# A change to a kernel

A Trainium2 kernel in Tile for eight cores. Each change is traced through the code before it is run; then its result is given, and at the end why.

## The inputs

From the reference program:

~~~python
D_MODEL = 1024
BATCH = 1
SEQ = 1024
DEPTH = 1
HEAD_DIM = 64
NSA_HEADS = 8
NSA_KV_HEADS = 2
NSA_GROUP = NSA_HEADS // NSA_KV_HEADS
CMP_BLOCK = 32
CMP_STRIDE = 16
CMP_HIDDEN = 256
SLC_BLOCK = 64
N_SELECT = 16
WINDOW = 512
NSA_Q_BLOCK = 64
N_BRANCH = 3
CONV_CHANNELS = 256
CONV_WIDTH = 31
GLA_HEADS = 4
GLA_KEY_DIM = 128
GLA_VALUE_DIM = 256
GLA_GATE_RANK = 16
GLA_TAU = 16.0
GLA_CHUNK = 64
REL_BUCKETS = 32
REL_MAX_DIST = 128
D_FF = -(-8 * D_MODEL // (3 * 256)) * 256
PLE_DIM = 256
EPS = 1e-6
NEG = -1e30
BIG = 1e30
D_MIX = NSA_HEADS * HEAD_DIM + CONV_CHANNELS + GLA_VALUE_DIM
IN_SPLITS = (
    NSA_HEADS * HEAD_DIM,
    NSA_KV_HEADS * HEAD_DIM, NSA_KV_HEADS * HEAD_DIM,
    NSA_KV_HEADS * HEAD_DIM, NSA_KV_HEADS * HEAD_DIM,
    NSA_KV_HEADS * HEAD_DIM, NSA_KV_HEADS * HEAD_DIM,
    NSA_HEADS * N_BRANCH,
    2 * CONV_CHANNELS,
    GLA_KEY_DIM, GLA_KEY_DIM, GLA_VALUE_DIM,
    GLA_GATE_RANK,
    GLA_VALUE_DIM,
)
D_IN = sum(IN_SPLITS)
~~~

The reference program's inputs, by name, type and shape, before any split over the cores:

~~~text
x: bfloat16 [1, 1024, 1024]
p: bfloat16 [1, 1, 1024, 256]
rel_bias: bfloat16 [32, 8]
mix_norm_g: bfloat16 [1, 1024]
w_in: bfloat16 [1, 1024, 2600]
w_out: bfloat16 [1, 1024, 1024]
cmp_pos_k: bfloat16 [1, 32, 64]
cmp_w1_k: bfloat16 [1, 2048, 256]
cmp_b1_k: bfloat16 [1, 256]
cmp_w2_k: bfloat16 [1, 256, 64]
cmp_pos_v: bfloat16 [1, 32, 64]
cmp_w1_v: bfloat16 [1, 2048, 256]
cmp_b1_v: bfloat16 [1, 256]
cmp_w2_v: bfloat16 [1, 256, 64]
conv_w: bfloat16 [1, 31, 256]
conv_b: bfloat16 [1, 256]
conv_ln_g: bfloat16 [1, 256]
conv_ln_b: bfloat16 [1, 256]
gla_w_alpha: bfloat16 [1, 16, 128]
gla_b_alpha: bfloat16 [1, 128]
gla_norm_g: bfloat16 [1, 256]
ffn_norm_g: bfloat16 [1, 1024]
ffn_w_gate: bfloat16 [1, 1024, 2816]
ffn_w_up: bfloat16 [1, 1024, 2816]
ffn_w_down: bfloat16 [1, 2816, 1024]
ple_norm_g: bfloat16 [1, 1024]
ple_w_gate: bfloat16 [1, 1024, 1024]
ple_w_proj: bfloat16 [1, 256, 1024]
final_norm_g: bfloat16 [1024]
~~~

## The kernel

This version passes the check below. Parts that the changes do not touch are left out, as marked.

~~~python
import math
import numpy as np
import ml_dtypes
import concourse.bass as bass
import concourse.tile as tile
from concourse import mybir
BF = mybir.dt.bfloat16
F32 = mybir.dt.float32
ACT = mybir.ActivationFunctionType
OP = mybir.AluOpType
AX = mybir.AxisListType
ALL8 = ("core_a", "core_b", "hbm")
GROUPS = [list(range(8))]
EPS = 1e-6
NEG = -1e30
from contextlib import ExitStack
NW = 10
# ... lines 18 to 33 left out
def _consts():
    bf = ml_dtypes.bfloat16
    i = np.arange(128)
    ident = (i[:, None] == i[None, :]).astype(np.float32)
    j128 = (i[:, None] + i[None, :] == 127).astype(np.float32)
    j63 = (i[:, None] + i[None, :] == 62).astype(np.float32)
    wk = np.where(i[None, :] >= i[:, None], NEG, 0.0)
# ... lines 41 to 43 left out
    cb = np.concatenate([ident, j128, j63, wk, wq, tri], axis=1).astype(bf)
# ... lines 45 to 48 left out
    oh = np.zeros((33, 2048), np.float32)
    oh[b, np.arange(2048)] += 1.0
    oh[31, :] -= 1.0
    oh[:, d < 0] = 0.0
    oh[32, d < 0] = NEG
    ind = np.zeros((3, 2, 1024), np.float32)
    ind[0, 0] = 1.0
    ind[1, 1] = 1.0
    ind[2, 0, 0:63] = 1.0
    return cb, cf, oh.astype(bf), ind.astype(bf)
def kernel(tc, ins, outs):
    nc = tc.nc
    V, S, P, T, Y = nc.vector, nc.scalar, nc.gpsimd, nc.tensor, nc.sync
    cb_np, cf_np, oh_np, ind_np = _consts()
    cb_d = nc.inline_tensor(cb_np, name="c_bf")
    cf_d = nc.inline_tensor(cf_np, name="c_f32")
    oh_d = nc.inline_tensor(oh_np, name="c_oh")
    ind_d = nc.inline_tensor(ind_np, name="c_ind")
    w3 = ins["w_in"][0].rearrange("(k p) c -> p k c", p=128)
    out = outs[0]
    vtab = nc.dram_tensor("vtab", [2048], BF)
    es = ExitStack()
    es.enter_context(tc.manual_schedule())
# ... lines 72 to 84 stand in the diff
        t = wts.tile(shape, BF, tag="w", bufs=NW, name=name)
        Y.dma_start(out=t[:], in_=src)
        return t
    def colsrc(nm, c0, n):
        return ins[nm][0].rearrange("(k p) c -> p k c", p=128)[:, :, c0:c0 + n]
# ... lines 90 to 96 stand in the diff
    Y.dma_start(out=xown[:], in_=ins["x"][0])
    vecA = main.tile([128, 128], BF, name="vecA")
# ... lines 99 to 105 stand in the diff
    def bcast(eng, nm, n, src):
        t = main.tile([128, n], BF, name="bc_" + nm)
        eng.dma_start(out=t[:], in_=src.to_broadcast([128, n]))
        return t
    sqk = wts.tile([64, 8, 3, 128], BF, tag="w", bufs=NW, name="sqk")
# ... lines 111 to 116 stand in the diff
    V.memset(rel[:], 1.0)
    P.dma_start(out=rel[0:32, :], in_=ins["rel_bias"][:, :])
    oh = wk.tile([33, 2048], BF, tag="xf", bufs=3, name="oh")
    P.dma_start(out=oh[:], in_=oh_d[:, :])
    P.dma_start(out=vecs[64:126, :], in_=ins["conv_w"][0].rearrange("l (h c) -> (l h) c", h=2))
    scr = nc.dram_tensor("scr", [8, 64], BF)
    gates_n = [0]
    def gate_on(ap):
        Y.dma_start(out=scr[gates_n[0]:gates_n[0] + 1, 0:ap.shape[-1]], in_=ap)
        gates_n[0] += 1
    mhalf = main.tile([128, 8], F32, name="mhalf")
    V.memset(mhalf[:], -0.5)
    pidp = P.partition_id()
    def rstd_of(sumsq, n, scale, w=1):
        t = wk.tile([128, w], F32, tag="rs%d" % w, bufs=4, name="rs")
        V.tensor_scalar(t[:], sumsq, scale, EPS, OP.mult, OP.add)
        r = wk.tile([128, w], F32, tag="rr%d" % w, bufs=4, name="rr")
        P.tensor_tensor(r[:], t[:], mhalf[:, 0:w], OP.pow)
        return r
    KV = at_.tile([128, 2, 8, 128], BF, name="KV")
    QK = at_.tile([128, 3, 8, 128], BF, name="QK")
    Vsw = at_.tile([128, 8, 134], BF, name="Vsw")
    HR = at_.tile([64, 8, 64], BF, name="HR")
    GA = at_.tile([128, 8, 65], F32, name="GA")
    HH = at_.tile([128, 9, 2, 32], BF, name="HH")
    RN = main.tile([128, 8, 64], BF, name="RN")
    Z = at_.tile([128, 8, 128], BF, name="Z")
    Zc = at_.tile([128, 3, 128], BF, name="Zc")
    Vc = at_.tile([128, 65], BF, name="Vc")
    gvz = at_.tile([128, 2, 256], BF, name="gvz")
    qtz = at_.tile([128, 4, 128], BF, name="qtz")
    Sz = at_.tile([128, 2, 256], BF, name="Sz")
    kca = at_.tile([128, 128], BF, name="kca")
    V.memset(HH[:, 0, :, :], 0.0)
    col_cm = tc.collective(
        replica_groups=GROUPS, sems=7,
        shared_outs=[KV[:], QK[0:64], Vsw[:], HR[:], GA[:], HH[:, 1:9], RN[:]])
    col = col_cm.__enter__()
    sems = list(col.sems)
    def xch(k, o, i, acquire, **kw):
        inc = col.remote_dma_broadcast_einops(o, i, remote_sem=sems[k], **kw)
        col.wait_inc(sems[k], inc, acquire=[acquire])
    hn = wk.tile([128, 1024], BF, tag="hn", bufs=2, name="hn")
    junk = wk.tile([128, 1024], BF, tag="junk", bufs=1, name="junk")
    ss = wk.tile([128, 1], F32, tag="ss", bufs=4, name="ss")
    S.activation(junk[:], xown[:], ACT.Square, accum_out=ss[:])
    r0 = rstd_of(ss[:], 1, 1.0 / 1024)
    V.tensor_scalar(hn[:], xown[:], r0[:], None, OP.mult)
    P.dma_start(out=vecs[32:64, 0:64], in_=ins["cmp_pos_k"][0])
    P.dma_start(out=vecs[32:64, 64:128], in_=ins["cmp_pos_v"][0])
    P.dma_start(out=vecs[0:1, 0:32], in_=ins["cmp_b1_k"][0:1, :])
    P.dma_start(out=vecs[0:1, 32:64], in_=ins["cmp_b1_v"][0:1, :])
    P.dma_start(out=vecs[8:16, :], in_=ins["ffn_norm_g"][0].rearrange("(a b) -> a b", b=128))
    P.dma_start(out=vecs[16:24, :], in_=ins["ple_norm_g"][0].rearrange("(a b) -> a b", b=128))
    WB = at_.tile([128, 32, 64], BF, name="WB")
    V.memset(WB[0:64, :, 32:64], 0.0)
    V.memset(WB[64:128, :, 0:32], 0.0)
# ... lines 174 to 231 stand in the diff
    P.dma_start(out=cf[:], in_=cf_d[:, :])
# ... lines 233 to 296 stand in the diff
    wo = [None, None]
    def ldo(c):
        wo[c] = wload(colsrc("w_out", c * 512, 512), [128, 8, 512], "wout%d" % c)
    pown = main.tile([128, 256], BF, name="pown")
    wpp = [None]
    def ldp():
        wpp[0] = wload(ins["ple_w_proj"][0].rearrange("(k p) c -> p k c", p=128), [128, 2, 1024], "wpp")
    fg, fu, fd, wpg = [None] * 6, [None] * 6, [None] * 6, [None] * 2
    def ldg(c, ld=wload):
        n = 512 if c < 5 else 256
        fg[c] = ld(colsrc("ffn_w_gate", c * 512, n), [128, 8, n], "fg%d" % c)
    def ldu(c, ld=wload):
        n = 512 if c < 5 else 256
        fu[c] = ld(colsrc("ffn_w_up", c * 512, n), [128, 8, n], "fu%d" % c)
# ... lines 311 to 326 stand in the diff
    hx = wk.tile([64, 2, 63], F32, tag="hx", name="hx")
    V.tensor_scalar(hx[:], phv, hb[:], 0.5, OP.add, OP.mult)
    he = wk.tile([64, 2, 63], F32, tag="he", name="he")
    S.activation(he[:], hx[:], ACT.Tanh)
    for g in range(2):
# ... lines 332 to 337 stand in the diff
    cvb = bcast(P, "cvb", 256, ins["conv_b"][0:1, :])
    P.dma_start(out=pown[:], in_=ins["p"][0, 0])
    fing = bcast(P, "fing", 1024, ins["final_norm_g"].rearrange("(a b) -> a b", a=1))
    gate_on(shd[0:1, 7, :])
# ... lines 342 to 352 stand in the diff
    kd = at_.tile([128, 128], BF, name="kd")
# ... lines 354 to 378 stand in the diff
            mm(ptk[:, 0:384], xT[:, k, :], C3[:, k, 128:512], k == 0, k == 7)
        S.copy(gv[:], ptk[:, 128:384])
        S.copy(gkt[:], ptk[:, 0:128])
        P.tensor_copy(gvz[0:64, 0, :], gv[0:64, :])
        P.tensor_copy(gvz[64:128, 1, :], gv[64:128, :])
    def gla1d():
        pcu = bank(name="pcu")
        mm(pcu[:, 0:128], la[:], cf[:, 0:128], True, True)
        mm(pcu[:, 128:256], cf[:, 128:256], la[:], True, True)
        S.activation(ekd[:], pcu[:, 128:256], ACT.Exp)
# ... lines 389 to 404 stand in the diff
        P.tensor_tensor(kt[:], gqk[:, 128:256], enb[:], OP.mult)
        for h in range(4):
            P.tensor_copy(qtz[h * 32:h * 32 + 32, h, :], qt[h * 32:h * 32 + 32, :])
    grg = main.tile([128, 256], F32, name="grg")
    def gla_gate():
        pgr = bank(name="pgr")
        for k in range(8):
            mm(pgr[:, 0:256], xT[:, k, :], C4[:, k, 16:272], k == 0, k == 7)
        e = wk.tile([128, 256], F32, tag="ge", name="ge")
        S.activation(e[:], pgr[:, 0:256], ACT.Tanh, scale=0.5)
        V.scalar_tensor_tensor(e[:], e[:], 1.0, pgr[:, 0:256], OP.add, OP.mult)
        P.tensor_scalar(e[:], e[:], 0.5, None, OP.mult)
        P.tensor_tensor(grg[:], e[:], glag[:], OP.mult)
    ysm = main.tile([128, 512], BF, name="ysm")
    ycv, ygl = ysm[:, 0:256], ysm[:, 256:512]
    Sx = at_.tile([128, 8, 64], F32, name="Sx")
    def gla_scan():
        P.memset(Sx[:, 0, :], 0.0)
        for n in range(7):
            P.tensor_scalar(Sx[:, n + 1, :], Sx[:, n, :], GA[:, n, 64:65], None, OP.mult)
            P.tensor_tensor(Sx[:, n + 1, :], Sx[:, n + 1, :], GA[:, n, 0:64], OP.add)
# ... lines 426 to 432 stand in the diff
    aT = at_.tile([128, 4, 128], BF, name="aT")
    def gla2a():
        pa = bank(name="pa")
        mm(pa[:], kt[:], qtz[:].rearrange("p a b -> p (a b)"), True, True)
        V.tensor_tensor(aT[:], pa[:].rearrange("p (a b) -> p a b", a=4), TRI.unsqueeze(1).to_broadcast([128, 4, 128]), OP.mult)
    def gla2b():
        po = bank(name="pogla")
        for c in range(2):
            mm(po[c * 64:c * 64 + 64, 0:256], qt[:, c * 64:c * 64 + 64], Sz[:, c, :], True, False, True)
        for h in range(4):
            mm(po[:, h * 64:h * 64 + 64], aT[:, h, :], gv[:, h * 64:h * 64 + 64], False, h == 3, True)
        o2 = wk.tile([128, 256], F32, tag="o2", bufs=1, name="o2")
        S.copy(o2[:], po[:, 0:256])
        osq = wk.tile([128, 256], F32, tag="osq", bufs=1, name="osq")
        P.tensor_tensor(osq[:], o2[:], o2[:], OP.mult)
        P.tensor_tensor(o2[:], o2[:], grg[:], OP.mult)
        G["o"] = (o2, osq)
    def gla2c():
        o2, osq = G["o"]
        oss = main.tile([128, 4], F32, name="oss")
        V.tensor_reduce(oss[:], osq[:].rearrange("p (a b) -> p a b", a=4), AX.X, OP.add)
        orr = rstd_of(oss[:], 4, 1.0 / 64, w=4)
        P.tensor_tensor(ygl.rearrange("p (a b) -> p a b", a=4), o2[:].rearrange("p (a b) -> p a b", a=4),
                        orr[:].unsqueeze(2).to_broadcast([128, 4, 64]), OP.mult)
    hT = main.tile([128, 2, 160], BF, name="hTc")
    def conv1():
        pc = bank(name="pconv")
        for b in range(4):
            proj(pc[:, b * 128:(b + 1) * 128], C5, b * 128)
        e = wk.tile([128, 256], F32, tag="ge", name="ce")
        S.activation(e[:], pc[:, 256:512], ACT.Tanh, scale=0.5)
        V.scalar_tensor_tensor(hT[:, :, 32:160], e[:].rearrange("p (a b) -> p a b", a=2), 1.0,
                               pc[:, 0:256].rearrange("p (a b) -> p a b", a=2), OP.add, OP.mult)
        xch(5, HH[:, 1:9], hT[:, :, 128:160], HH[:, 1:9], repeat="R p h t -> S p R h t")
        gate_on(hT[0:1, 1, 128:160])
        ldp()
        ldg(0)
        ldu(0)
# ... lines 471 to 479 stand in the diff
            mm(pcv[:, h2 * 128:(h2 + 1) * 128], hT[:, h2, 2 + l:130 + l], DG[h2][:, l, :], l == 0, l == 30)
        if h2 == 0:
            return
        ldd(1)
        ldg(2)
        cy = main.tile([128, 256], F32, name="cy")
        V.tensor_tensor(cy[:], pcv[:, 0:256], cvb[:], OP.add)
        bst = main.tile([128, 6], F32, name="bst")
        V.bn_stats(bst[:], cy[:])
        mv = main.tile([128, 2], F32, name="mv")
        V.bn_aggr(mv[:], bst[:])
        cr = rstd_of(mv[:, 1:2], 1, 1.0)
        G["cv"] = (cy, mv, cr)
    def conv3():
        cy, mv, cr = G["cv"]
        P.tensor_scalar(cy[:], cy[:], mv[:, 0:1], cr[:], OP.subtract, OP.mult)
        P.tensor_tensor(cy[:], cy[:], lng[:], OP.mult)
        P.tensor_tensor(cy[:], cy[:], lnb[:], OP.add)
        P.tensor_scalar(cy[:], cy[:], 0.5, None, OP.mult)
    def conv4():
        cy, mv, cr = G["cv"]
        e2 = wk.tile([128, 256], F32, tag="ge", name="ge2")
        S.activation(e2[:], cy[:], ACT.Tanh)
        P.tensor_scalar(e2[:], e2[:], 1.0, None, OP.add)
        P.tensor_tensor(ycv, e2[:], cy[:], OP.mult)
    gate = Vsw[:, :, 130:133]
    sn = main.tile([128, 8, 64], BF, name="sn")
    Q = [QK[:, b, :, :].rearrange("p a b -> p (a b)") for b in range(3)]
    qa, KA = Q[0], (None, Q[1], Q[2])
    def cmp_kv():
        pk = bank(name="pkc")
        for r in range(8):
            mm(pk[0:64, 0:63], W2[:, r, 0, :], HR[:, r, 0:63], r == 0, r == 7)
        for r in range(8):
            mm(pk[0:63, 64:128], HR[:, r, 0:63], W2[:, r, 1, :], r == 0, r == 7)
        V.tensor_copy(kca[0:64, 0:63], pk[0:64, 0:63])
        S.copy(Vc[0:63, 0:64], pk[0:63, 64:128])
    def cmp_max():
        pc = bank(name="pc1")
        for i in range(8):
            o = pc[:, i * 64:i * 64 + 63]
            mm(o, qa[:, i * 128:(i + 1) * 128], kca[:, 0:63], True, False, True)
            mm(o, HC[:, i * 128:(i + 1) * 128], J63[:, 0:63], False, True, True)
        pcv_ = pc[:].rearrange("p (a b) -> p a b", a=8)
        V.tensor_reduce(Zc[:, :, 96:97], pcv_[:, 5:8, 0:63], AX.X, OP.max, negate=True)
        V.tensor_reduce(Z[:, 0:5, 96:97], pcv_[:, 0:5, 0:63], AX.X, OP.max, negate=True)
        V.tensor_scalar(Z[:, 0, 96:97], Z[:, 0, 96:97], 1e20, None, OP.min)
    def cmp_row():
        pz = bank(name="pzc")
        for a in range(3):
            mm(pz[:, a * 128:a * 128 + 128], Zc[:, a, :], ident, True, True, True)
        V.tensor_copy(qa[96:97, 640:1024], pz[96:97, 0:384])
    def pass1(i, br):
# ... lines 533 to 536 left out
        pq = big("pq")
        for b0 in range(0, n, 512):
            b1 = min(n, b0 + 512)
            adds = []
            for j in range(j0, i + 1):
                o = (j - j0) * 128
                if b0 <= o < b1:
# ... lines 544 to 547 left out
                    elif br == 2 and j == i - 4:
                        adds.append((o, ident, WQ))
            mm(pq[:, b0:b1], qi, ka[:, j0 * 128 + b0:j0 * 128 + b1], True, not adds, True)
            for t, (o, l, r) in enumerate(adds):
                mm(pq[:, o:o + 128], l, r, False, t == len(adds) - 1, True)
        V.tensor_reduce(Z[:, i, 63 + br:64 + br], pq[:, 0:n], AX.X, OP.max, negate=True)
    opair = [None]
    def maxrow(i):
        pz = bank(name="pz")
        mm(pz[:, 0:128], Z[:, i, :], ident, True, True)
# ... lines 558 to 562 left out
    def chunk(bl, ex, c):
        part = bl[c * 4:c * 4 + 4]
        pT = bank(name="pT", tag="p2")
        for t, (i, br, j) in enumerate(part):
            qi = qa[:, i * 128:(i + 1) * 128]
            o = pT[:, t * 128:(t + 1) * 128]
            add = None
            if br == 0:
                add = (J63, HC[:, i * 128:(i + 1) * 128])
                mm(o, kca[:], qi, True, False, True)
            else:
                if j == i:
                    add = (J128, HT[:, 0:128])
                elif j == i - 1:
                    add = (J128, HT[:, 128:256])
                elif br == 2 and j == i - 4:
                    add = (ident, WK)
                mm(o, KA[br][:, j * 128:(j + 1) * 128], qi, True, add is None, True)
            if add:
                mm(o, add[0], add[1], False, True, True)
        n = len(part) * 128
        S.activation(ex[:, c * 512:c * 512 + n], pT[:, 0:n], ACT.Exp)
    def pvc(bl, ex, ts):
        for t in ts:
            if t >= len(bl):
                continue
            i, br, j = bl[t]
            po = opair[0][:, (i % 2) * 195:(i % 2) * 195 + 195]
            rhs = Vc[:] if br == 0 else Vsw[:, j, (br - 1) * 65:br * 65]
            mm(po[:, br * 65:br * 65 + 65], ex[:, t * 128:(t + 1) * 128], rhs, False, br == 0, True)
    def combine(i0):
        pair = opair[0][:, 0:390].rearrange("p (a b c) -> p a b c", a=2, b=3)
        dn = wk.tile([128, 2, 3], F32, tag="dn", name="dn")
        V.tensor_scalar(dn[:], pair[:, :, :, 64:65].rearrange("p a b c -> p a (b c)"), 1e-30, None, OP.max)
        V.reciprocal(dn[:], dn[:])
        V.tensor_tensor(dn[:], dn[:], gate[:, i0:i0 + 2, :], OP.mult)
# ... lines 599 to 625 stand in the diff
            pass1(7 - n // 2, 1 + n % 2)
    for n in range(4):
        p1(n)
        if n == 2:
            maxrow(7)
    maxrow(6)
    cmpl = [(7, 0, 0), (6, 0, 0), (5, 0, 0)]
    exc = at_.tile([128, 384], BF, name="exc")
    for i in range(7, -1, -1):
        bl = blocks(i)
        ex = at_.tile([128, 13 * 128], BF, tag="ex", bufs=2, name="ex")
        nch = (len(bl) + 3) // 4
        if i == 5:
            chunk(cmpl, exc, 0)
            pvc(cmpl, exc, (0, 1))
            combine(6)
        for c in range(max(nch, 2)):
            if c < nch:
                chunk(bl, ex, c)
            if c < 2:
# ... lines 646 to 651 stand in the diff
            if 0 < c <= nch:
                pvc(bl, ex, range(c * 4 - 4, c * 4))
        if i > 1:
            maxrow(i - 2)
        if max(nch, 2) == nch:
            pvc(bl, ex, range(nch * 4 - 4, len(bl)))
        if i == 5:
            pvc(cmpl, exc, (2,))
        if i % 2 == 0 and i < 6:
            combine(i)
    xch(6, RN[:], sn[:], RN[:], rearrange="R p S f -> S p R f")
    col_cm.__exit__(None, None, None)
    at_cm.__exit__(None, None, None)
    late = es.enter_context(tc.tile_pool(name="late", bufs=1, reuse_waits="tile"))
    def lload(src, shape, name):
        t = late.tile(shape, BF, tag="l", bufs=NL, name=name)
        Y.dma_start(out=t[:], in_=src)
        return t
    gate_on(RN[0:1, 7, :])
    ldu(2, lload)
    ldd(2, lload)
    ldg(3, lload)
    ldu(3, lload)
    ldd(3, lload)
    ldg(4)
    ldu(4)
    ldd(4)
    ldg(5)
    ldu(5)
    ldd(5)
# ... lines 682 to 697 stand in the diff
    V.tensor_copy(yT[:, 0:4, :], pty[:, 0:512].rearrange("p (a b) -> p a b", a=4))
    x1 = wk.tile([128, 1024], F32, tag="xf", bufs=3, name="x1")
    junk2 = wk.tile([128, 1024], BF, tag="junk", bufs=1, name="junk2")
    def sumsq(x, c, ss):
        sl = slice(c * 512, c * 512 + 512)
        S.activation(junk2[:, sl], x[:, sl], ACT.Square, accum_out=ss[:, c:c + 1])
    def rstd2(ss):
        t = wk.tile([128, 2], F32, tag="rs2", bufs=2, name="rs2")
        V.tensor_scalar(t[:, 0:1], ss[:, 0:1], 1.0 / 1024, EPS, OP.mult, OP.add)
        V.scalar_tensor_tensor(t[:, 1:2], ss[:, 1:2], 1.0 / 1024, t[:, 0:1], OP.mult, OP.add)
        r = wk.tile([128, 1], F32, tag="rr1", bufs=4, name="rr")
        P.tensor_tensor(r[:], t[:, 1:2], mhalf[:, 0:1], OP.pow)
        return r
    ssx = main.tile([128, 6], F32, name="ssx")
# ... lines 712 to 719 stand in the diff
    h1 = wk.tile([128, 1024], BF, tag="hn", bufs=2, name="h1")
# ... lines 721 to 738 stand in the diff
        for f in range(nb):
            kk = c * 4 + f
            for hf in range(2):
                mm(pd[hf][:], at[:, f * 128:(f + 1) * 128], fd[c][:, f, hf * 512:(hf + 1) * 512], kk == 0, kk == 21)
    at = gateup(0)
    for c in range(1, 7):
        at2 = gateup(c) if c < 6 else None
        down(c - 1, at)
        at = at2
    col = es.enter_context(tc.collective(replica_groups=GROUPS, sems=2, shared_outs=[evr[0][:], evr[1][:]]))
    sems = list(col.sems)
    x2 = wk.tile([128, 1024], F32, tag="xf", bufs=3, name="x2")
    x2b = wk.tile([128, 1024], BF, tag="hn", bufs=2, name="x2b")
    for c in range(2):
        sl = slice(c * 512, c * 512 + 512)
        V.tensor_tensor(x2[:, sl], pd[c][:], x1[:, sl], OP.add)
        S.copy(x2b[:, sl], x2[:, sl])
    warm(6)
    x2T = transp(x2b, cols[:, 16:24], "x2T")
    for c in range(2):
        sumsq(x2, c, ssx[:, 2:4])
# ... lines 760 to 774 stand in the diff
        V.tensor_tensor(x3g[:, sl], x3[:, sl], fing[:, sl], OP.mult)
    r3 = rstd2(ssx[:, 4:6])
    fin = wk.tile([128, 1024], BF, tag="hn", bufs=2, name="fin")
    ov = out[0].rearrange("(r p) f -> p r f", r=8)
    for c in range(2):
        sl = slice(c * 512, c * 512 + 512)
        if c == 0:
            V.tensor_scalar(fin[:, sl], x3g[:, sl], r3[:], None, OP.mult)
        else:
            S.activation(fin[:, sl], x3g[:, sl], ACT.Copy, scale=r3[:])
        inc = col.remote_dma_broadcast_einops(evr[c][:], fin[:, sl], remote_sem=sems[c], repeat="R p f -> S p R f")
        col.wait_inc(sems[c], inc, acquire=[evr[c][:]])
    for c in range(2):
        Y.dma_start(out=ov[:, :, c * 512:c * 512 + 512], in_=evr[c][:])
    es.close()
~~~

## The check

Each version is built for the chip and then run in the instruction-level simulator with its race detector on. The run must end, and the outputs must be finite and agree with the reference within bounds. A version can fail by a data race, a semaphore race, a deadlock, NaN or inf, wrong values, a read of memory that it has not written, or a refusal by the build. The simulator fills memory that was never written with NaN and refuses most reads of bytes that still belong to an earlier tile. Tile gives a tile its slot at its first write; tiles of one tag take their slots in the order in which the code first writes them, while other ready work may be reordered; a deadlock over slots is found when the kernel is built.

## Change 1, to the kernel above

~~~diff
--- before.py
+++ after.py
@@ -72,13 +72,20 @@
     main = es.enter_context(tc.tile_pool(name="main", bufs=1))
     wk = es.enter_context(tc.tile_pool(name="wk", bufs=2))
     wts = es.enter_context(tc.tile_pool(name="wts", bufs=1))
-    ps = es.enter_context(tc.tile_pool(name="ps", bufs=2, space=bass.MemoryType.PSUM))
+    psn = [tc.tile_pool(name="psA", bufs=8, space=bass.MemoryType.PSUM)]
+    psp = [psn[0].__enter__()]
+    def next_psum(name, last=False):
+        psn[0].__exit__(None, None, None)
+        psn[0] = tc.tile_pool(name=name, bufs=8, space=bass.MemoryType.PSUM, reuse_waits="tile")
+        psp[0] = es.enter_context(psn[0]) if last else psn[0].__enter__()
     at_cm = tc.tile_pool(name="attn", bufs=1)
     at_ = at_cm.__enter__()
     def bank(dt=F32, n=512, name=None, tag="bk"):
-        return ps.tile([128, n], dt, tag=tag, bufs=2 if tag == "p2" else 1, name=name or "pst")
+        return psp[0].tile([128, n], dt, tag=tag, bufs=2 if tag == "p2" else 1, name=name or "pst")
+    def sbank(dt=F32, n=512, name=None):
+        return psp[0].tile([128, n], dt, tag="b", bufs=8, name=name or "pst")
     def big(name):
-        return ps.tile([128, 1024], F32, tag="bb", bufs=2, name=name)
+        return psp[0].tile([128, 1024], F32, tag="bb", bufs=2, name=name)
     def mm(o, l, r, st, sp, skip=False):
         T.matmul(o, l, r, start=st, stop=sp, skip_group_check=skip)
     def wload(src, shape, name):
@@ -90,7 +97,7 @@
     zw = main.tile([128, 512], BF, name="zw")
     V.memset(zw[:], 0.0)
     def warm(n):
-        pw = bank(name="pw", tag="p2")
+        pw = sbank(name="pw")
         for _ in range(n):
             mm(pw[:], zw[:, 0:128], zw[:], True, True, True)
     xown = main.tile([128, 1024], BF, name="xown")
@@ -99,7 +106,7 @@
     V.memset(vecA[:], 0.0)
     S.dma_start(out=vecA[0:8, :], in_=ins["mix_norm_g"][0].rearrange("(a b) -> a b", b=128))
     cb = main.tile([128, 768], BF, name="cb")
-    S.dma_start(out=cb[:], in_=cb_d[:, :])
+    Y.dma_start(out=cb[:], in_=cb_d[:, :])
     ident, J128, J63 = cb[:, 0:128], cb[:, 128:256], cb[:, 256:384]
     WK, WQ, TRI = cb[:, 384:512], cb[:, 512:640], cb[:, 640:768]
     ident = cb[:, 0:128]
@@ -111,6 +118,8 @@
     C0 = wload(w3[:, :, 512:896], [128, 8, 384], "C0")
     C1 = wload(w3[:, :, 896:1304], [128, 8, 408], "C1")
     C2 = wload(w3[:, :, 0:512], [128, 8, 512], "C2")
+    wga = main.tile([128, 8, 16], BF, name="wga")
+    S.dma_start(out=wga[:], in_=w3[:, :, 2328:2344])
     vecs = main.tile([128, 128], BF, name="vecs")
     V.memset(vecs[:], 0.0)
     rel = main.tile([33, 1], BF, name="rel")
@@ -174,58 +183,70 @@
     P.dma_start(out=WB[0:64, :, 0:32], in_=ins["cmp_w1_k"][0].rearrange("(l d) h -> d l h", d=64))
     P.dma_start(out=WB[64:128, :, 32:64], in_=ins["cmp_w1_v"][0].rearrange("(l d) h -> d l h", d=64))
     def transp(h, gcols, name):
-        p_ = bank(BF, n=1024, name="pt_" + name, tag="p2")
+        pa_ = sbank(BF, n=1024, name="pta_" + name)
+        pb_ = sbank(BF, n=1024, name="ptb_" + name)
         for k in range(8):
-            T.transpose(p_[:, k * 128:(k + 1) * 128], h[:, k * 128:(k + 1) * 128], ident)
+            o = pa_[:, k * 128:(k + 1) * 128] if k < 5 else pb_[:, (k - 5) * 128:(k - 4) * 128]
+            T.transpose(o, h[:, k * 128:(k + 1) * 128], ident)
         o = wk.tile([128, 8, 128], BF, tag="hT", bufs=2, name=name)
-        V.tensor_tensor(o[:, 0:5, :], p_[:, 0:640].rearrange("p (a b) -> p a b", a=5),
+        V.tensor_tensor(o[:, 0:5, :], pa_[:, 0:640].rearrange("p (a b) -> p a b", a=5),
                         gcols[:, 0:5].unsqueeze(2).to_broadcast([128, 5, 128]), OP.mult)
         for k in range(5, 8):
-            S.activation(o[:, k, :], p_[:, k * 128:(k + 1) * 128], ACT.Copy, scale=gcols[:, k:k + 1])
+            S.activation(o[:, k, :], pb_[:, (k - 5) * 128:(k - 4) * 128], ACT.Copy, scale=gcols[:, k:k + 1])
         return o
     warm(13)
-    pt = bank(BF, name="pt_vecA")
+    pt = sbank(BF, name="pt_vecA")
     T.transpose(pt[:, 0:128], vecA[:], ident)
     colA = main.tile([128, 8], F32, name="colA")
     V.tensor_copy(colA[:], pt[:, 0:8])
     xT = transp(hn, colA[:], "xT")
-    V.memset(kca[:], 0.0)
+    warm(2)
+    zb = zw[64:128, :].unsqueeze(1)
+    for b in range(3):
+        S.activation(QK[64:128, b, :, :].rearrange("p a b -> p (a b)").rearrange("p (a b) -> p a b", a=2),
+                     zb.to_broadcast([64, 2, 512]), ACT.Copy)
+    V.tensor_copy(kca[:], zw[:, 0:128])
     V.memset(kca[96:97, 0:63], 1.0)
-    V.memset(Z[:], 0.0)
-    V.memset(Zc[:], 0.0)
-    V.memset(Vc[:], 0.0)
-    V.memset(Vc[0:63, 64:65], 1.0)
-    V.memset(gvz[:], 0.0)
-    V.memset(qtz[:], 0.0)
-    V.memset(Sz[:], 0.0)
-    pt = bank(BF, name="pt_vec")
-    T.transpose(pt[:, 0:128], vecs[:], ident)
-    cols = main.tile([128, 128], F32, name="cols")
-    V.tensor_copy(cols[:], pt[:, 0:128])
-    posT = main.tile([128, 32], BF, name="posT")
-    V.tensor_copy(posT[:], cols[:, 32:64])
+    V.tensor_copy(Zc[:].rearrange("p a b -> p (a b)"), zw[:, 0:384])
     C3 = wts.tile([128, 8, 512], BF, tag="w", bufs=NW, name="C3")
     C4 = wts.tile([128, 8, 272], BF, tag="w", bufs=NW, name="C4")
     C5 = wts.tile([128, 8, 512], BF, tag="w", bufs=NW, name="C5")
     DG = [wts.tile([128, 31, 128], BF, tag="w", bufs=NW, name="DG%d" % c) for c in range(2)]
-    def build_dg(a, b):
+    cols = main.tile([128, 128], F32, name="cols")
+    posT = main.tile([128, 32], BF, name="posT")
+    def build_dg(a, b, eng):
         for t in range(a, b):
             c = cols[:, 64 + (t % 31) * 2 + t // 31:65 + (t % 31) * 2 + t // 31]
-            V.tensor_scalar(DG[t // 31][:, t % 31, :], ident, c, 0.5, OP.mult, OP.mult)
+            if eng is S:
+                S.activation(DG[t // 31][:, t % 31, :], ident, ACT.Copy, scale=c)
+            else:
+                eng.tensor_scalar(DG[t // 31][:, t % 31, :], ident, c, None, OP.mult)
+    skv = at_.tile([128, 2, 128], BF, name="skv")
+    sv = at_.tile([128, 8, 134], BF, name="sv")
+    def proj(o, w, c0):
+        for k in range(8):
+            mm(o, w[:, k, c0:c0 + o.shape[0]], xT[:, k, :], k == 0, k == 7)
+    pk = [sbank(name="pkv%d" % t) for t in range(2)]
+    for t in range(2):
+        proj(pk[t][:, 0:128], C0, t * 128)
+    V.tensor_copy(skv[0:64, 0, :], pk[0][0:64, 0:128])
+    S.copy(skv[64:128, 0, :], pk[1][0:64, 0:128])
+    V.tensor_copy(skv[0:64, 1, :], pk[0][64:128, 0:128])
+    S.copy(skv[64:128, 1, :], pk[1][64:128, 0:128])
+    xch(0, KV[:], skv[:], KV[:], repeat="R p g t -> S p g R t")
     vrow = wk.tile([1, 2048], BF, tag="xf", bufs=3, name="vrow")
-    for c in range(2):
-        pv = big("pv")
-        for h in range(2):
-            mm(pv[0:1, h * 512:h * 512 + 512], rel[:], oh[:, c * 1024 + h * 512:c * 1024 + h * 512 + 512], True, True)
-        if c == 0:
-            S.copy(vrow[:, c * 1024:(c + 1) * 1024], pv[0:1, :])
+    for c in range(4):
+        pv = sbank(name="pv")
+        mm(pv[0:1, :], rel[:], oh[:, c * 512:c * 512 + 512], True, True)
+        if c % 2 == 0:
+            S.copy(vrow[:, c * 512:(c + 1) * 512], pv[0:1, :])
         else:
-            V.tensor_copy(vrow[:, c * 1024:(c + 1) * 1024], pv[0:1, :])
+            V.tensor_copy(vrow[:, c * 512:(c + 1) * 512], pv[0:1, :])
     S.dma_start(out=vtab[:].rearrange("(a b) -> a b", a=1), in_=vrow[:])
     HT = at_.tile([128, 256], BF, name="HT")
     HC = at_.tile([128, 1024], BF, name="HC")
     vt = vtab[:]
-    V.memset(HC[:], 0.0)
+    V.tensor_copy(HC[:].rearrange("p (a b) -> p a b", a=2), zw[:].unsqueeze(1).to_broadcast([128, 2, 512]))
     Y.dma_start(out=HT[:], in_=bass.AP(tensor=vt.tensor, offset=896, ap=[[1, 128], [1, 256]]))
     Y.dma_start(out=HC[0:63, :], in_=bass.AP(tensor=vt.tensor, offset=0, ap=[[16, 63], [1, 1024]]))
     cf = main.tile([128, 256], F32, name="cf")
@@ -233,64 +254,71 @@
     walpha = main.tile([16, 128], BF, name="walpha")
     P.dma_start(out=walpha[:], in_=ins["gla_w_alpha"][0])
     balpha = bcast(P, "balpha", 128, ins["gla_b_alpha"][0:1, :])
+    pt = sbank(BF, name="pt_vec")
+    T.transpose(pt[:, 0:128], vecs[:], ident)
+    V.tensor_copy(cols[:], pt[:, 0:128])
+    V.tensor_copy(posT[:], cols[:, 32:64])
+    V.tensor_scalar(cols[:, 64:126], cols[:, 64:126], 0.5, None, OP.mult)
+    pks, pkw = sbank(name="pks"), sbank(name="pkw")
+    proj(pks[:, 0:128], C0, 256)
+    proj(pkw[:, 0:128], C1, 128)
+    V.memset(sv[:, :, 64:65], 1.0)
+    V.memset(sv[:, :, 129:130], 1.0)
+    V.memset(sv[:, :, 133:134], 0.0)
+    for g in range(2):
+        V.tensor_copy(sqk[:, g * 4:g * 4 + 4, 1, :], pks[g * 64:g * 64 + 64, 0:128].unsqueeze(1).to_broadcast([64, 4, 128]))
+        S.copy(sqk[:, g * 4:g * 4 + 4, 2, :], pkw[g * 64:g * 64 + 64, 0:128].unsqueeze(1).to_broadcast([64, 4, 128]))
+    pvs, pvw = sbank(name="pvs"), sbank(name="pvw")
+    for k in range(8):
+        mm(pvs[:, 0:128], xT[:, k, :], C1[:, k, 0:128], k == 0, k == 7)
+    for k in range(8):
+        mm(pvw[:, 0:152], xT[:, k, :], C1[:, k, 256:408], k == 0, k == 7)
+    pga = sbank(name="pga")
+    gaT = main.tile([16, 128], BF, name="gaT")
+    proj(pga[0:16, 0:128], wga, 0)
+    eg = wk.tile([128, 24], F32, tag="eg", name="eg")
+    S.activation(eg[:], pvw[:, 128:152], ACT.Tanh, scale=0.5)
+    for g in range(2):
+        V.tensor_copy(sv[:, g * 4:g * 4 + 4, 0:64], pvs[:, g * 64:g * 64 + 64].unsqueeze(1).to_broadcast([128, 4, 64]))
+        S.copy(sv[:, g * 4:g * 4 + 4, 65:129], pvw[:, g * 64:g * 64 + 64].unsqueeze(1).to_broadcast([128, 4, 64]))
+    V.tensor_copy(gaT[:], pga[0:16, 0:128])
+    V.tensor_scalar(sv[:, :, 130:133], eg[:].rearrange("p (a b) -> p a b", a=8), 0.5, 0.5, OP.mult, OP.add)
+    pla = sbank(name="pla")
+    mm(pla[:, 0:128], gaT[:], walpha[:], True, True)
+    xa = at_.tile([128, 128], F32, name="xa")
+    ab = at_.tile([128, 128], F32, name="ab")
+    la = at_.tile([128, 128], F32, name="la")
+    V.tensor_tensor(xa[:], pla[:, 0:128], balpha[:], OP.add)
+    V.scalar_tensor_tensor(ab[:], xa[:], -1.0, xa[:], OP.mult, OP.min)
+    build_dg(0, 10, V)
+    pq = [sbank(name="pq%d" % t) for t in range(2)]
+    for b in range(4):
+        proj(pq[b // 2][:, (b % 2) * 128:(b % 2) * 128 + 128], C2, b * 128)
+    for t in range(2):
+        p3 = pq[t][:, 0:256].rearrange("p (a b) -> p a b", a=2)
+        for o in range(2):
+            dst, src = sqk[:, 4 * t + o:4 * t + o + 3:2, 0, :], p3[o * 64:o * 64 + 64]
+            if t == 0:
+                V.tensor_scalar(dst, src, 0.125, None, OP.mult)
+            else:
+                S.activation(dst, src, ACT.Copy, scale=0.125)
+    xch(1, QK[0:64], sqk[:], QK[0:64], rearrange="R p S b t -> S p b R t")
+    xch(2, Vsw[:], sv[:], Vsw[:], rearrange="R p S f -> S p R f")
+    S.activation(ab[:], ab[:], ACT.Exp)
+    S.activation(ab[:], ab[:], ACT.Ln, bias=1.0)
+    V.scalar_tensor_tensor(la[:], xa[:], 0.0, ab[:], OP.min, OP.subtract)
+    V.memset(QK[64:65, 1, :, :], 1.0)
+    V.memset(QK[64:66, 2, :, :], 1.0)
+    V.tensor_copy(QK[64:65, 2, :, :].rearrange("p a b -> p (a b)").rearrange("p (a b) -> p a b", a=2),
+                  zw[64:65, :].unsqueeze(1).to_broadcast([1, 2, 512]))
+    V.tensor_copy(Z[:].rearrange("p a b -> p (a b)").rearrange("p (a b) -> p a b", a=2), zw[:].unsqueeze(1).to_broadcast([128, 2, 512]))
+    V.memset(Vc[:], 0.0)
+    V.memset(Vc[0:63, 64:65], 1.0)
     W2 = at_.tile([64, 8, 2, 64], BF, name="W2")
     V.memset(W2[0:32, :, 1, :], 0.0)
     V.memset(W2[32:64, :, 0, :], 0.0)
     P.dma_start(out=W2[0:32, :, 0, :], in_=ins["cmp_w2_k"][0].rearrange("(r j) d -> j r d", j=32))
     P.dma_start(out=W2[32:64, :, 1, :], in_=ins["cmp_w2_v"][0].rearrange("(r j) d -> j r d", j=32))
-    skv = at_.tile([128, 2, 128], BF, name="skv")
-    sv = at_.tile([128, 8, 134], BF, name="sv")
-    V.memset(sv[:], 1.0)
-    def proj(o, w, c0):
-        for k in range(8):
-            mm(o, w[:, k, c0:c0 + o.shape[0]], xT[:, k, :], k == 0, k == 7)
-    pk = bank(name="pkv")
-    proj(pk[:, 0:128], C0, 0)
-    proj(pk[:, 128:256], C0, 128)
-    pkv = pk[:, 0:256].rearrange("p (a b) -> p a b", a=2)
-    V.tensor_copy(skv[0:64, 0, :], pkv[0:64, 0, :])
-    S.copy(skv[64:128, 1, :], pkv[64:128, 1, :])
-    V.tensor_copy(skv[0:64, 1, :], pkv[64:128, 0, :])
-    S.copy(skv[64:128, 0, :], pkv[0:64, 1, :])
-    xch(0, KV[:], skv[:], KV[:], repeat="R p g t -> S p g R t")
-    V.memset(QK[64:128], 0.0)
-    V.memset(QK[64:65, 1, :, :], 1.0)
-    V.memset(QK[64:66, 2, :, :], 1.0)
-    V.memset(QK[64:65, 2, :, :], 0.0)
-    build_dg(0, 14)
-    pk = bank(name="pksw", tag="p2")
-    proj(pk[:, 0:128], C0, 256)
-    proj(pk[:, 128:256], C1, 128)
-    for g in range(2):
-        src = pk[g * 64:g * 64 + 64, 0:256].rearrange("p (a b) -> p a b", a=2).unsqueeze(1).to_broadcast([64, 4, 2, 128])
-        if g == 0:
-            S.copy(sqk[:, 0:4, 1:3, :], src)
-        else:
-            V.tensor_copy(sqk[:, 4:8, 1:3, :], src)
-    pv = bank(name="pvsw", tag="p2")
-    for k in range(8):
-        mm(pv[:, 0:128], xT[:, k, :], C1[:, k, 0:128], k == 0, k == 7)
-    for k in range(8):
-        mm(pv[:, 128:280], xT[:, k, :], C1[:, k, 256:408], k == 0, k == 7)
-    eg = wk.tile([128, 24], F32, tag="eg", name="eg")
-    S.activation(eg[:], pv[:, 256:280], ACT.Tanh, scale=0.5)
-    for g in range(2):
-        src = pv[:, 0:256].rearrange("p (t g d) -> p t g d", t=2, g=2)[:, :, g, :].unsqueeze(1).to_broadcast([128, 4, 2, 64])
-        dst = sv[:, g * 4:g * 4 + 4, 0:130].rearrange("p s (t d) -> p s t d", t=2)[:, :, :, 0:64]
-        if g == 0:
-            S.copy(dst, src)
-        else:
-            V.tensor_copy(dst, src)
-    V.tensor_scalar(sv[:, :, 130:133], eg[:].rearrange("p (a b) -> p a b", a=8), 0.5, 0.5, OP.mult, OP.add)
-    build_dg(14, 26)
-    pq = bank(name="pq", tag="po")
-    for b in range(4):
-        proj(pq[:, b * 128:(b + 1) * 128], C2, b * 128)
-    pq3 = pq[:].rearrange("p (a b) -> p a b", a=4)
-    S.activation(sqk[:, 0:8:2, 0, :], pq3[0:64], ACT.Copy, scale=0.125)
-    V.tensor_scalar(sqk[:, 1:8:2, 0, :], pq3[64:128], 0.125, None, OP.mult)
-    xch(1, QK[0:64], sqk[:], QK[0:64], rearrange="R p S b t -> S p b R t")
-    xch(2, Vsw[:], sv[:], Vsw[:], rearrange="R p S f -> S p R f")
     gate_on(sqk[0:1, 7, 0, 0:64])
     Y.dma_start(out=C3[:], in_=w3[:, :, 1816:2328])
     Y.dma_start(out=C4[:], in_=w3[:, :, 2328:2600])
@@ -311,16 +339,17 @@
     def ldd(c, ld=wload):
         n = 4 if c < 5 else 2
         fd[c] = ld(ins["ffn_w_down"][0].rearrange("(k p) c -> p k c", p=128)[:, c * 4:c * 4 + n, :], [128, n, 1024], "fd%d" % c)
-    build_dg(26, 62)
-    pb = bank(name="pbias")
+    pb = sbank(name="pbias")
     for l in range(32):
         mm(pb[0:64, 0:1], WB[:, l, :], posT[:, l:l + 1], l == 0, l == 31)
     hb = main.tile([64, 1], F32, name="hb")
     V.tensor_tensor(hb[:], pb[0:64, 0:1], cols[0:64, 0:1], OP.add)
+    build_dg(10, 24, V)
+    build_dg(31, 49, S)
     shd = at_.tile([64, 8, 64], BF, name="shd")
-    V.memset(shd[:], 0.0)
+    V.memset(shd[:, :, 63:64], 0.0)
     KVf = KV[:].rearrange("p g a b -> p g (a b)")
-    ph = bank(name="phid", tag="p2")
+    ph = sbank(name="phid")
     phv = ph[0:64, 0:126].rearrange("p (g n) -> p g n", g=2)
     for l in range(32):
         mm(phv, WB[:, l, :], KVf[:, :, l:l + 993:16], l == 0, l == 31)
@@ -332,6 +361,8 @@
         V.scalar_tensor_tensor(shd[:, g * 4:g * 4 + 4, 0:63], he[:, g, :].unsqueeze(1).to_broadcast([64, 4, 63]), 1.0,
                                hx[:, g, :].unsqueeze(1).to_broadcast([64, 4, 63]), OP.add, OP.mult)
     xch(3, HR[:], shd[:], HR[:], rearrange="R p S f -> S p R f")
+    build_dg(24, 31, P)
+    build_dg(49, 62, P)
     glag = bcast(P, "glag", 256, ins["gla_norm_g"][0:1, :])
     lng = bcast(P, "lng", 256, ins["conv_ln_g"][0:1, :])
     lnb = bcast(P, "lnb", 256, ins["conv_ln_b"][0:1, :])
@@ -342,11 +373,13 @@
     Y.dma_start(out=C5[:], in_=w3[:, :, 1304:1816])
     ldo(0)
     ldo(1)
+    for t in (gvz, qtz, Sz):
+        S.activation(t[:].rearrange("p a b -> p (a b)"), zw[:], ACT.Copy)
+    next_psum("psB")
     G = {}
     gqk = at_.tile([128, 256], F32, name="gqk")
     gv = at_.tile([128, 256], BF, name="gv")
     gkt = at_.tile([128, 128], F32, name="gkt")
-    la = at_.tile([128, 128], F32, name="la")
     eb = at_.tile([128, 128], F32, name="eb")
     enb = at_.tile([128, 128], F32, name="enb")
     ekd = at_.tile([128, 128], F32, name="ekd")
@@ -354,25 +387,11 @@
     qt = at_.tile([128, 128], BF, name="qt")
     kt = at_.tile([128, 128], BF, name="kt")
     sg_ = at_.tile([128, 65], F32, name="sgla")
-    gaT = at_.tile([16, 128], BF, name="gaT")
-    def gla1a():
-        pga = bank(name="pga")
-        proj(pga[0:16, 0:128], C4, 0)
-        S.copy(gaT[:], pga[0:16, 0:128])
-    xa = at_.tile([128, 128], F32, name="xa")
-    ab = at_.tile([128, 128], F32, name="ab")
     def gla1b():
         pfm = bank(name="pfm")
         proj(pfm[:, 0:128], C3, 0)
         proj(pfm[:, 128:256], C3, 128)
-        mm(pfm[:, 256:384], gaT[:], walpha[:], True, True)
-        V.tensor_tensor(xa[:], pfm[:, 256:384], balpha[:], OP.add)
         S.copy(gqk[:], pfm[:, 0:256])
-        V.scalar_tensor_tensor(ab[:], xa[:], -1.0, xa[:], OP.mult, OP.min)
-    def gla1b2():
-        S.activation(ab[:], ab[:], ACT.Exp)
-        S.activation(ab[:], ab[:], ACT.Ln, bias=1.0)
-        V.scalar_tensor_tensor(la[:], xa[:], 0.0, ab[:], OP.min, OP.subtract)
     def gla1c():
         ptk = bank(name="ptk")
         for k in range(8):
@@ -389,16 +408,17 @@
         S.activation(eb[:], pcu[:, 0:128], ACT.Exp)
         S.activation(enb[:], pcu[:, 0:128], ACT.Exp, scale=-1.0)
         P.tensor_tensor(kd[:], gkt[:], ekd[:], OP.mult)
-    U0 = at_.tile([128, 64], F32, name="U0")
+    U01 = at_.tile([128, 2, 64], F32, name="U01")
+    U0 = U01[:, 0, :]
     def gla1e():
         pU = bank(name="pU")
         mm(pU[:], kd[:], gvz[:].rearrange("p a b -> p (a b)"), True, True)
         for h in range(4):
             r = slice(h * 32, h * 32 + 32)
-            c = slice(h * 64, h * 64 + 64)
-            S.copy(U0[r, :], pU[r, c])
-            V.scalar_tensor_tensor(sg_[r, 0:64], U0[r, :], eb[r, 127:128], pU[r, 256 + h * 64:256 + h * 64 + 64], OP.mult, OP.add)
-        V.tensor_tensor(sg_[:, 64:65], eb[:, 63:64], eb[:, 127:128], OP.mult)
+            S.copy(U01[r, :, :], pU[:].rearrange("p (c f) -> p c f", c=2)[r, :, h * 64:h * 64 + 64])
+        P.tensor_scalar(sg_[:, 0:64], U0, eb[:, 127:128], None, OP.mult)
+        P.tensor_tensor(sg_[:, 0:64], sg_[:, 0:64], U01[:, 1, :], OP.add)
+        P.tensor_tensor(sg_[:, 64:65], eb[:, 63:64], eb[:, 127:128], OP.mult)
         xch(4, GA[:], sg_[:], GA[:], repeat="R p f -> S p R f")
         P.tensor_scalar(qt[:], gqk[:, 0:128], 32.0 ** -0.5, None, OP.mult)
         P.tensor_tensor(qt[:], qt[:], eb[:], OP.mult)
@@ -426,7 +446,7 @@
         S0 = at_.tile([128, 2, 64], F32, name="S0")
         P.tensor_copy(S0[:, 0, :], Sx[:, bass.ds(pidp, 1), :].rearrange("p o f -> p (o f)"))
         P.tensor_scalar(S0[:, 1, :], S0[:, 0, :], eb[:, 63:64], None, OP.mult)
-        P.tensor_tensor(S0[:, 1, :], S0[:, 1, :], U0[:], OP.add)
+        P.tensor_tensor(S0[:, 1, :], S0[:, 1, :], U0, OP.add)
         for h in range(4):
             r = slice(h * 32, h * 32 + 32)
             P.tensor_copy(Sz[r, :, h * 64:h * 64 + 64], S0[r, :, :])
@@ -471,9 +491,10 @@
         ldd(0)
         ldg(1)
         ldu(1)
+    def halo():
+        P.tensor_copy(hT[:, :, 0:32], HH[:, bass.ds(pidp, 1), :, :].rearrange("p o h t -> p (o h) t"))
     def conv2(h2):
         if h2 == 0:
-            P.tensor_copy(hT[:, :, 0:32], HH[:, bass.ds(pidp, 1), :, :].rearrange("p o h t -> p (o h) t"))
             G["pcv"] = bank(name="pcv")
         pcv = G["pcv"]
         for l in range(31):
@@ -599,27 +620,32 @@
         t0 = at_.tile([128, 2, 3, 64], F32, tag="t0", bufs=2, name="t0")
         V.tensor_tensor(t0[:], pair[:, :, :, 0:64], dn[:].unsqueeze(3).to_broadcast([128, 2, 3, 64]), OP.mult)
         t1 = at_.tile([128, 2, 64], F32, tag="t1", bufs=2, name="t1")
-        V.tensor_tensor(t1[:], t0[:, :, 0, :], t0[:, :, 1, :], OP.add)
-        V.tensor_tensor(sn[:, i0:i0 + 2, :], t1[:], t0[:, :, 2, :], OP.add)
+        E = V if i0 == 0 else P
+        E.tensor_tensor(t1[:], t0[:, :, 0, :], t0[:, :, 1, :], OP.add)
+        E.tensor_tensor(sn[:, i0:i0 + 2, :], t1[:], t0[:, :, 2, :], OP.add)
     def ple_proj():
-        ptp = bank(BF, n=1024, name="ptp")
+        ptp = sbank(BF, n=1024, name="ptp")
         for k in range(2):
             T.transpose(ptp[:, k * 128:(k + 1) * 128], pown[:, k * 128:(k + 1) * 128], ident)
         pT_ = wk.tile([128, 256], BF, tag="pT_", bufs=1, name="pT_")
         V.tensor_copy(pT_[:], ptp[:, 0:256])
         for c in range(2):
-            pb2 = bank(name="ppp")
+            pb2 = sbank(name="ppp")
             for k in range(2):
                 mm(pb2[:], pT_[:, k * 128:(k + 1) * 128], wpp[0][:, k, c * 512:(c + 1) * 512], k == 0, k == 1)
             S.activation(pph[:, c * 512:(c + 1) * 512], pb2[:], ACT.Copy, scale=0.5)
     pph = main.tile([128, 1024], BF, name="pph")
     yT = main.tile([128, 8, 128], BF, name="yT")
+    def keep(n=1):
+        for _ in range(n):
+            mm(opair[0][:, 0:390], zw[:, 0:128], zw[:, 0:390], False, False, True)
     fills = {
-        (7, 0): [gla1a], (7, 1): [gla1b], (7, 2): [gla1b2, gla1c], (7, 3): [cmp_kv],
-        (6, 0): [cmp_max, gla1d], (6, 1): [cmp_row, gla1e], (6, 2): [conv1],
-        (5, 0): [gla_gate], (5, 1): [gla2a], (5, 2): [gla_scan],
-        (4, 0): [lambda: conv2(0)], (4, 1): [lambda: conv2(1)], (4, 2): [conv3],
-        (3, 0): [gla2b], (3, 1): [conv4, gla2c],
+        (7, 0): [gla1b], (7, 1): [gla1d], (7, 2): [gla1c], (7, 3): [cmp_kv],
+        (6, 0): [cmp_max, gla1e], (6, 1): [cmp_row], (6, 2): [conv1],
+        (5, 0): [gla_gate], (5, 1): [gla2a], (5, 2): [halo],
+        (4, 0): [lambda: conv2(0)], (4, 1): [lambda: conv2(1)], (4, 2): [gla_scan],
+        (3, 0): [conv3], (3, 1): [gla2b],
+        (2, 0): [conv4], (2, 1): [gla2c],
     }
     def p1(n):
         if 0 <= n < 16:
@@ -646,6 +672,8 @@
                 p1((7 - i) * 2 + 4 + c)
             for f in fills.get((i, c), []):
                 f()
+            if i < 5 and not (i % 2 == 1 and c == 0):
+                keep()
             if c == 0 and i % 2 == 1:
                 opair[0] = bank(name="po", tag="po")
                 mm(opair[0][:, 0:390], ident, zw[:, 0:390], True, False, True)
@@ -682,16 +710,18 @@
     for c in range(2):
         wpg[c] = wload(colsrc("ple_w_gate", c * 512, 512), [128, 8, 512], "wpg%d" % c)
     evr = [wts.tile([128, 8, 512], BF, tag="w", bufs=NW, name="evr%d" % c) for c in range(2)]
-    ptz = bank(BF, n=1024, name="ptz", tag="p2")
+    next_psum("psC", True)
+    ptz = sbank(BF, n=1024, name="ptz")
     for k in range(4):
         T.transpose(ptz[:, k * 128:(k + 1) * 128], ysm[:, k * 128:(k + 1) * 128], ident)
     V.tensor_copy(yT[:, 4:8, :], ptz[:, 0:512].rearrange("p (a b) -> p a b", a=4))
     ple_proj()
-    px = big("px1")
+    px = [sbank(name="px%d" % c) for c in range(2)]
     for c in range(2):
         for k in range(4, 8):
-            mm(px[:, c * 512:(c + 1) * 512], yT[:, k, :], wo[c][:, k, :], k == 4, False)
-    pty = bank(BF, n=1024, name="pty2", tag="p2")
+            mm(px[c][:], yT[:, k, :], wo[c][:, k, :], k == 4, False)
+    warm(4)
+    pty = sbank(BF, n=1024, name="pty2")
     RNf = RN[:].rearrange("p a b -> p (a b)")
     for k in range(4):
         T.transpose(pty[:, k * 128:(k + 1) * 128], RNf[:, k * 128:(k + 1) * 128], ident)
@@ -712,8 +742,8 @@
     for c in range(2):
         sl = slice(c * 512, c * 512 + 512)
         for k in range(4):
-            mm(px[:, sl], yT[:, k, :], wo[c][:, k, :], False, k == 3)
-        V.tensor_tensor(x1[:, sl], px[:, sl], xown[:, sl], OP.add)
+            mm(px[c][:], yT[:, k, :], wo[c][:, k, :], False, k == 3)
+        V.tensor_tensor(x1[:, sl], px[c][:], xown[:, sl], OP.add)
         sumsq(x1, c, ssx[:, 0:2])
     warm(8)
     r1 = rstd2(ssx[:, 0:2])
@@ -721,18 +751,18 @@
     V.tensor_scalar(h1[:, 0:512], x1[:, 0:512], r1[:], None, OP.mult)
     S.activation(h1[:, 512:1024], x1[:, 512:1024], ACT.Copy, scale=r1[:])
     h1T = transp(h1, cols[:, 8:16], "h1T")
-    pd = [bank(name="pd0", tag="po"), bank(name="pd1", tag="bk")]
+    pd = [sbank(name="pd0"), sbank(name="pd1")]
     def gateup(c):
         nb = 4 if c < 5 else 2
-        pgu = big("pgu")
-        for wt, o in ((fg[c], 0), (fu[c], 512)):
+        pgu = [sbank(name="pg"), sbank(name="pu")]
+        for wt, o in ((fg[c], 0), (fu[c], 1)):
             for f in range(nb):
                 for k in range(8):
-                    mm(pgu[:, o + f * 128:o + (f + 1) * 128], wt[:, k, f * 128:(f + 1) * 128], h1T[:, k, :], k == 0, k == 7)
+                    mm(pgu[o][:, f * 128:(f + 1) * 128], wt[:, k, f * 128:(f + 1) * 128], h1T[:, k, :], k == 0, k == 7)
         sg = wk.tile([128, 512], BF, tag="sg", bufs=2, name="sg")
-        S.activation(sg[:, 0:nb * 128], pgu[:, 0:nb * 128], ACT.Silu)
+        S.activation(sg[:, 0:nb * 128], pgu[0][:, 0:nb * 128], ACT.Silu)
         at = wk.tile([128, 512], BF, tag="at", bufs=2, name="at")
-        V.tensor_tensor(at[:, 0:nb * 128], pgu[:, 512:512 + nb * 128], sg[:, 0:nb * 128], OP.mult)
+        V.tensor_tensor(at[:, 0:nb * 128], pgu[1][:, 0:nb * 128], sg[:, 0:nb * 128], OP.mult)
         return at
     def down(c, at):
         nb = 4 if c < 5 else 2
@@ -760,15 +790,15 @@
     r2 = rstd2(ssx[:, 2:4])
     r2h = main.tile([128, 1], F32, name="r2h")
     V.tensor_scalar(r2h[:], r2[:], 0.5, None, OP.mult)
-    pgt = big("pgt")
+    pgt = [sbank(name="pgt%d" % c) for c in range(2)]
     th = wk.tile([128, 1024], F32, tag="xf", bufs=3, name="th")
     x3 = wk.tile([128, 1024], F32, tag="xf", bufs=3, name="x3")
     x3g = main.tile([128, 1024], F32, name="x3g")
     for c in range(2):
         sl = slice(c * 512, c * 512 + 512)
         for k in range(8):
-            mm(pgt[:, sl], x2T[:, k, :], wpg[c][:, k, :], k == 0, k == 7)
-        S.activation(th[:, sl], pgt[:, sl], ACT.Tanh, scale=r2h[:])
+            mm(pgt[c][:], x2T[:, k, :], wpg[c][:, k, :], k == 0, k == 7)
+        S.activation(th[:, sl], pgt[c][:], ACT.Tanh, scale=r2h[:])
         V.scalar_tensor_tensor(th[:, sl], th[:, sl], 1.0, pph[:, sl], OP.add, OP.mult)
         V.tensor_tensor(x3[:, sl], th[:, sl], x2[:, sl], OP.add)
         sumsq(x3, c, ssx[:, 4:6])
~~~

### Trace

1. The diff in order.
- One PSUM pool becomes three in turn (psA, psB, psC), with a helper `sbank` using tag "b" of 8 slots.
- `warm` moves to `sbank`, the `cb` load moves to queue `Y`, and `wga` is a new tile.
- `transp` splits over two banks. Zeroing moves to `S` and `V`, and `build_dg` takes an engine.
- The projections are rewritten for KV, `sqk`, `sv` and q. The alpha part of the GLA (`gaT`, `xa`, `ab`, `la`) moves forward.
- `shd` gets a narrower memset, and `next_psum("psB")` follows.
- `gla1a` and `gla1b2` go. `gla1b` shrinks and `gla1e` moves work to `P`.
- `halo` is split off `conv2`, `combine` picks an engine, and `keep` is added.
- `fills` is reordered.

2. PSUM space. psA holds only tag "b", 8 banks. In psB the tags are "bk" 1, "p2" 2, "bb" two tiles of 4 KiB each (4 banks) and "po" 1, together 8. psC again holds only "b", 8. Does anything call `sbank` while psB is open? The printed callers are `warm(13)`, `warm(2)` and the front projections before `next_psum("psB")`, and `warm(4)`, `warm(8)`, `warm(6)`, `ple_proj` and the tail after `next_psum("psC", True)`. No ninth bank is asked for.

3. psC rotation. `pd0` and `pd1` are first written in `down(0)`, after `gateup(0)` and `gateup(1)`. Then `gateup(2)` to `gateup(5)` write 8 more tiles while the two `pd` banks stay live. A strict ring would come back to a live `pd`. Slots come from a free pool, with six left for short-lived pairs, so no cycle is shown.

4. KV and `sqk`. Old `skv[64:128, 0]` came from `pkv[0:64, 1]`, and the new one from `pk[1][0:64]`, which is the same block. The slice of `skv` at index 1 matches too. For q, block b = 2t + m goes to head 4t + o + 2m. With t = 1, o = 1 the slice `5:8:2` gives heads 5 and 7 from blocks 2 and 3, as before. All 8 heads are covered.

5. `sv` no longer starts as all ones. Columns 0 to 63 and 65 to 128 come from `pvs` and `pvw`, 64 and 129 are 1, 130 to 132 are gates and 133 is 0. That makes 134 columns, each written before `xch(2, ...)`. The gate source `pvw[:, 128:152]` is old `pv[:, 256:280]`.

6. `shd` loses its full memset. The loop over g writes `0:63` for entries 0 to 3 and 4 to 7, and the memset writes column 63, so every byte is written. The zero rows of `QK` use 64 × 2 × 512 elements for 64 × 8 × 128, and the ones on rows 64 and 65 follow on `V`.

7. `build_dg` ranges: 0–10 and 10–24 on `V`, 31–49 on `S`, 24–31 and 49–62 on `P`. Their union is 0 to 61, each once. The factor 0.5 now sits in `cols[:, 64:126]`, scaled after `posT` is copied and before the first call. Columns 8 to 23 stay untouched.

8. Tag "w". The first writes now run C0, C1, C2, `sqk`, DG0, C3, C4, DG1, C5, wout0; wout1 is the eleventh. `sqk` and DG0 have swapped places. In a strict ring `fu0` would follow `sqk`, and `fd0` would follow DG0, hence `conv2(0)`. `conv2(0)` needs nothing from a later load, so even then the queue advances.

9. Alpha path. `wga` holds columns 2328 to 2343, the first 16 of old C4. `proj(pga[0:16, 0:128], wga, 0)` takes `w[:, k, 0:16]`. `walpha` and `balpha` are loaded by earlier lines, and `la` is written before the main loop, so `gla1d` has its `la`.

10. `fills` is the reordered dictionary, so each function's producers need checking. At i = 7, `blocks(7)` is expected to give 13 blocks (`ex` is 13 × 128), `nch` = 4, and c runs 0, 1, 2, 3. The calls are:
- (7, 0) `gla1b`, which writes `gqk`.
- (7, 1) `gla1d`.
- (7, 2) `gla1c`.
- (7, 3) `cmp_kv`.
Before the change `gla1c` was at (7, 2) and `gla1d` at (6, 0). The two have changed order.

11. Does `gla1d` read anything of `gla1c`? Its body writes `ekd`, `eb` and `enb` from `pcu`, then has `P.tensor_tensor(kd[:], gkt[:], ekd[:], OP.mult)`. The printed lines that mention `gkt` otherwise are its `at_.tile` declaration and `S.copy(gkt[:], ptk[:, 0:128])` in `gla1c`. That copy is now issued one fill later.

12. Could something close this? The line is in `gla1d`, not `gla1e`: it stands directly after the `enb` activation and before `U01 = at_.tile(...)`, which is at outer level. No earlier memset of `gkt` is printed, and `gkt` is not among the tiles zeroed by `for t in (gvz, qtz, Sz)`. The dependency tracker orders accesses by the order in which the code makes them. The multiply comes first, so no read-after-write edge exists; the later `S.copy` instead gets a write-after-read edge behind it. No schedule feeds `kd` the right data.

13. Consequence. At the multiply `gkt` has had no write at all. Its 512 bytes per partition are unwritten, and a tile with no first write does not even have a slot. Were the read to go through, `kd` would be NaN, then `pU`, `sg_` and `GA` on all cores through `xch(4, ...)`. The read itself is met first.

14. Remaining order. `gla1e` at (6, 0) follows `gla1c`, so `gvz` is filled in time. `halo` at (5, 2) follows `conv1` at (6, 2), whose `xch(5, ...)` fills `HH`. `gla_scan` at (4, 2) precedes `gla2b` at (3, 1), and `conv3` precedes `conv4`. These hold.

15. `keep` adds a zero product with start off to `opair[0]`. It runs for i < 5, except at odd i with c = 0, where the old bank has been combined. At i = 4 it hits the bank opened at i = 5, which is still live. The seed matmul set `has_written` over columns 0 to 389, and by the Trainium skill's PSUM page a matmul without the first flag adds there, so zero is added.

16. Weighing. The one fault is certain on every schedule: `gla1d` reads `gkt` before `gla1c` writes it. The forecast is a read of never-written memory. A NaN downstream or a refusal by the builder of a slotless tile are the less likely names for it.

Verdict before the run: it reads memory that it has not written, or goes out of bounds (chance of passing: 3 in 100).

### Result

The version read memory that it had not written, or went out of bounds.

~~~text
concourse.bass_interp.WorkerFailure: Worker process crashed during simulation: 3 (exit code 1), 4 (exit code 1), 6 (exit code 1), 7 (exit code 1), 8 (exit code 1)
Worker 3 raised RuntimeError: Attempt to read data for sbuf tensor gkt_578 (id: 76) accessed memory that's uninitialized
(The other workers' errors are in this exception's `raised`, and on stderr.)
~~~

## Trying a fix

Steps 10 to 13 found this fault. Worker 3's `gkt_578` (id 76) is the `gkt` read by `gla1d`; the other workers' messages are cut. The `kd` multiply must follow both writes, so it belongs at the end of `gla1c`, which keeps the new fill order.

~~~diff
--- before.py
+++ after.py
@@ -401,4 +401,5 @@
         P.tensor_copy(gvz[0:64, 0, :], gv[0:64, :])
         P.tensor_copy(gvz[64:128, 1, :], gv[64:128, :])
+        P.tensor_tensor(kd[:], gkt[:], ekd[:], OP.mult)
     def gla1d():
         pcu = bank(name="pcu")
@@ -408,5 +409,4 @@
         S.activation(eb[:], pcu[:, 0:128], ACT.Exp)
         S.activation(enb[:], pcu[:, 0:128], ACT.Exp, scale=-1.0)
-        P.tensor_tensor(kd[:], gkt[:], ekd[:], OP.mult)
     U01 = at_.tile([128, 2, 64], F32, name="U01")
     U0 = U01[:, 0, :]
~~~

At (7, 1) `gla1d` writes `ekd`; at (7, 2) `gla1c` writes `gkt` and then multiplies; `gla1e` reads `kd` only at (6, 0). The read therefore has both producers, and no tile or bank is added. The main risk is a fault hidden behind this crash, in the later halo, `keep` or third PSUM pool, none of which the run is shown to have reached. A pass is likely. Chance of passing: 82 in 100.

The patched version passed the check.

The pass confirms that the cause was right and shows no second fault behind it; the patched version was not run on a chip. The patch cures the fault and adds no order beyond what the data need, apart from the multiply now standing behind the two `gvz` copies on `P`. The new `fills` order and the rest of the change stay. The start of `gla1e` would also have served for the moved line.

## Why change 1 failed

Dependencies follow the order in which the code makes the accesses, here the order in which the loop calls the functions in `fills`: a read made before a tile's write cannot wait for it. Before the change `gla1c` at `(7, 2)` came ahead of `gla1d` at `(6, 0)`, which protected the read.

A chip would be harmed too (not run): with no check, `kd` would be built from leftover SBUF bytes, and `pU`, `sg_` and the exchanged `GA` from `kd`.

The trace in hindsight. Steps 10 to 12 decided it, and they hold. Recounted and right: 13 blocks give `nch` 4; the psB tags give 1 + 2 + 4 + 1 = 8 banks; `build_dg` covers 0 to 61 once; `gkt` holds 512 bytes per partition.

The block count in step 10 rests on the left-out `blocks`, and step 3 on the free-pool account of slots. The result settles step 16's doubt: the build did not refuse the read, and the simulator stopped at it. The trace named no second fault. The patched version's pass shows that the bank rotation, the "w" order and `keep` meet the check.

To carry over. When a change reorders a table of deferred functions such as `fills`, list for each moved function every tile it reads or writes. Confirm that each read still comes after the write it needs, and that no write has moved ahead of a read that needs the old value.
